# A change to a kernel

A Trainium2 kernel in Tile. Each change is traced through the code before it is run; then its result is given, and at the end why.

## The reference

~~~python
import numpy as np
def setup_inputs():
    batch, n_heads, seq, head_dim = 8, 12, 1024, 64
    return {
        "attn_weights": np.random.randn(batch, n_heads, seq, seq).astype(np.float32),
        "v": np.random.randn(batch, n_heads, seq, head_dim).astype(np.float32),
    }
def reference(attn_weights: np.ndarray, v: np.ndarray) -> np.ndarray:
    return np.einsum('bhqs,bhsd->bhqd', attn_weights, v).astype(np.float32)
import numpy as _np_drawn
_drawn = setup_inputs
def setup_inputs():
    _np_drawn.random.seed(5946337)
    return _drawn()
~~~

## The kernel

This version passes the check below.

~~~python
from contextlib import ExitStack
import concourse.bass as bass
import concourse.tile as tile
from concourse import bass_utils, mybir
from concourse.bass import ds, ts
from concourse._compat import with_exitstack
@with_exitstack
def kernel_body(
    ctx: ExitStack,
    tc: tile.TileContext,
    attn_weights: bass.AP,
    v: bass.AP,
    out: bass.AP,
):
    nc = tc.nc
    fp32 = mybir.dt.float32
    bf16 = mybir.dt.bfloat16
    PE, DVE, ACT = (getattr(mybir.EngineType, x) for x in ("PE", "DVE", "Activation"))
    B, H, Q, S = attn_weights.shape
    D = v.shape[-1]
    NH = B * H
    P = 128
    VH = 4
    VP = P // VH
    G = Q // VP // 2
    GH = G // 2
    HP = P // 2
    KW = S // (2 * P)
    SB = S // P
    VB = S // VP // SB
    NV = NH // VH
    NU = 2 * NV
    HELD_FROM = NV - 8
    BY_SYNC = NV - 4
    RING = 5
    NO = 2 * RING
    HALVED = NU - 2
    def slot(q):
        return q % NO
    attn_q = attn_weights.rearrange("b (hq four) (p r) s -> (b hq) (four p) (r s)", four=VH, p=VP)
    out_q = out.rearrange("b (hq four) (p r) d -> (b hq) (four p) (r d)", four=VH, p=VP)
    out_2 = out.rearrange("b h q d -> (b h) q d").rearrange(
        "(hq two four) (p r) d -> hq (four p) two (r d)", two=2, four=VH, p=VP
    )
    v_2 = v.rearrange("b h q d -> (b h) q d").rearrange(
        "(hq two four) (p r) d -> hq (four p) two (r d)", two=2, four=VH, p=VP
    )
    def on_dve(g):
        return g % 8 in (0, 2, 4, 5, 7)
    def count_of(g):
        return sum(on_dve(x) == on_dve(g) for x in range(g + 1))
    PER_DVE = sum(on_dve(g) for g in range(G))
    PER_ACT = G - PER_DVE
    with tc.tile_critical(no_gpsimd_drain=True):
        sem = tc.alloc_semaphore
        sb = lambda name, shape, dt: nc.alloc_sbuf_tensor(name, shape, dt).ap()
        ident = sb("ident", [P, P], fp32)
        spread = sb("spread", [P, VB, P], bf16)
        abf = [sb(f"abf{i}", [P, G, S], bf16) for i in range(2)]
        at = sb("at", [P, G, KW, P, 2], bf16)
        vr = sb("vr", [P, 2, VB, SB * D], bf16)
        vbf = sb("vbf", [P, SB, VH, D], bf16)
        ot = sb("ot", [P, GH, P], fp32)
        osb = sb("osb", [P, NO, 2 * G, D], fp32)
        v32 = osb[:, ds(NO - 2, 2)].rearrange("p n r d -> p (n r d)")
        bank = [nc.alloc_psum_tensor(f"bank{i}", [P, 512], fp32).ap() for i in range(8)]
        pt = [b.rearrange("p (k j) -> p k j", k=KW) for b in bank[:4]]
        po = bank[4:6]
        px = bank[6:8]
        s_abf = [sem(f"s_abf{i}") for i in range(2)]
        s_second = {n: sem(f"s_second{n}") for n in range(HALVED, NU)}
        s_v0, s_v = sem("s_v0"), sem("s_v")
        s_osb = [sem(f"s_osb{i}") for i in range(2)]
        s_held, s_end = sem("s_held"), sem("s_end")
        s_t = {True: sem("s_t_dve"), False: sem("s_t_act")}
        s_sp = [sem("s_sp_dve"), sem("s_sp_act")]
        s_m = [sem("s_m_dve"), sem("s_m_act")]
        s_back = sem("s_back")
        s_cp = [sem(f"s_cp{g}") for g in range(G - 4)]
        s_last = [sem("s_last_dve"), sem("s_last_act")]
        s_ot = [sem(f"s_ot{h}") for h in range(2)]
        s_vbf = [sem(f"s_vbf{h}") for h in range(2)]
        s_out, s_fin = sem("s_out"), [sem("s_fin0"), sem("s_fin1")]
        s_memset, s_const, s_vr = sem("s_memset"), sem("s_const"), sem("s_vr")
        s_half, s_free = sem("s_half"), sem("s_free")
        pe = nc.tensor
        def transpose_g(a, g, n):
            if g >= 4:
                pe.wait_ge(s_cp[g - 4], n)
            words = a[:, g].bitcast(fp32).rearrange("p (c k) -> p k c", k=KW)
            for k in range(KW):
                last = pe.matmul(
                    out=pt[g % 4][:, k],
                    lhsT=words[:, k],
                    rhs=ident,
                    is_transpose=True,
                    start=(k == 0),
                    stop=(k == KW - 1),
                )
            last.then_inc(s_t[on_dve(g)])
        def spread_v(two, banks):
            for h, ps in enumerate(banks):
                rows = ds(h * VP, VP)
                for b in range(VB):
                    last = pe.matmul(
                        out=ps,
                        lhsT=spread[rows, b],
                        rhs=vr[rows, two, b],
                        start=(b == 0),
                        stop=(b == VB - 1),
                    )
                last.then_inc(s_sp[h % 2])
        def transpose_back(parts=((0, 4, px[0]), (4, 4, px[1]))):
            for j0, jn, ps in parts:
                for j in range(jn):
                    last = pe.matmul(
                        out=ps[:, ds(j * P, P)],
                        lhsT=ot[:, j0 + j],
                        rhs=ident,
                        is_transpose=True,
                        start=(j == 0),
                        stop=(j == jn - 1),
                    )
                last.then_inc(s_back)
        def multiply(outs, h, half):
            n = 0
            for kw in range(KW):
                for par in range(2):
                    last = pe.matmul(
                        out=outs,
                        lhsT=vbf[:, 2 * kw + par, h],
                        rhs=at[:, ds(half * GH, GH), kw, ds(h * VP, VP), par],
                        start=(n == 0),
                        stop=(n == SB - 1),
                    )
                    n += 1
            return last
        def wait_both(s, n):
            for x in s:
                pe.wait_ge(x, n)
        def pe_unit(i, n, loaded, it):
            pe.wait_ge(*loaded)
            for g in range(G):
                if g == GH:
                    pe.wait_ge(s_half, n)
                transpose_g(abf[i], g, n)
            wait_both(s_ot, n)
            if i == 0:
                pe.wait_ge(s_vr, it)
                odd = pe.snap((it - 1) % 2)
                with pe.If(odd > 0):
                    spread_v(1, po + px)
                with pe.Else():
                    spread_v(0, po + px)
                wait_both(s_vbf, it * 2)
            transpose_back()
            wait_both(s_last, n)
            for hp in range(2):
                for h in range(2):
                    for half in range(2):
                        outs = po[hp][ds(half * D, D), ds(h * GH * VP, GH * VP)]
                        last = multiply(outs, 2 * hp + h, half)
                last.then_inc(s_m[hp])
        pe.wait_ge(s_const, 1 + VH)
        with nc.Fori(1, NV + 1, 1, engines=(PE,)) as it:
            loaded = pe.snap(it * 16)
            second = pe.snap(it * 2)
            first = pe.snap(second - 1)
            pe_unit(0, first, (s_abf[0], loaded), it)
            pe_unit(1, second, (s_abf[1], loaded), it)
        wait_both(s_ot, NU + 1)
        transpose_back()
        def engine(dve):
            eng = nc.vector if dve else nc.scalar
            copy = nc.vector.tensor_copy if dve else nc.scalar.copy
            per = PER_DVE if dve else PER_ACT
            e = 0 if dve else 1
            def spread_copy(h, ps, count):
                eng.wait_ge(s_sp[e], count)
                copy(
                    out=vbf[:, :, h], in_=ps.rearrange("p (k d) -> p k d", k=SB)
                ).then_inc(s_vbf[e])
            def back_copy(rows, j0, jn, ps, count):
                eng.wait_ge(s_back, count)
                return copy(
                    out=rows.rearrange("p (half j) d -> p j half d", half=2)[:, ds(j0, jn)],
                    in_=ps[:, ds(0, jn * P)].rearrange("p (j half d) -> p j half d", half=2, d=D),
                )
            def back_copies(rows, count, free=None):
                if free is not None:
                    eng.wait_ge(s_free, free)
                for k in range(2):
                    last = back_copy(rows, 4 * k, 4, px[k], count + k + 1)
                last.then_inc(s_out)
            def copy_g(g, count):
                eng.wait_ge(s_t[dve], count)
                ins = copy(
                    out=at[:, g].rearrange("c k j two -> c (k j two)"),
                    in_=bank[g % 4].bitcast(bf16),
                )
                if g < G - 4:
                    ins.then_inc(s_cp[g])
                elif g == (G - 1 if dve else G - 2):
                    ins.then_inc(s_last[e])
            def product(count):
                eng.wait_ge(s_m[e], count)
                copy(
                    out=ot.rearrange("c j (h p) -> c h j p", h=VH)[:, ds(2 * e, 2)],
                    in_=po[e].rearrange("c (h j p) -> c h j p", h=2, j=GH),
                ).then_inc(s_ot[e])
            mine = [g for g in range(G) if on_dve(g) == dve]
            def unit(n, base, rows, free):
                of_t, of_sp, of_back, of_m = base
                for g in mine:
                    copy_g(g, of_t + (n * per + count_of(g)))
                if n % 2 == 0:
                    spread_copy(e, po[e], of_sp + (n + 1))
                    spread_copy(2 + e, px[e], of_sp + (n + 2))
                if not dve:
                    back_copies(rows, of_back + 2 * n, free)
                product(of_m + (n + 1))
            un = 2 if dve else 4
            with nc.Fori(1, 2 * NV // un + 1, 1, engines=(DVE if dve else ACT,)) as it:
                base = [eng.snap(it * (un * k) - un * k) for k in (per, 1, 2, 1)]
                if not dve:
                    free = eng.snap(it + 0)
                    this = eng.snap((it - 1) % RING * 2)
                    last = eng.snap((it + (RING - 2)) % RING * 2)
                for n in range(un):
                    rows = None
                    if not dve:
                        at_slot = last + 1 if n == 0 else this + (n - 1) // 2
                        rows = osb[:, ds(at_slot, 1), ds((n - 1) % 2 * G, G)].rearrange(
                            "p one r d -> p (one r) d"
                        )
                    unit(n, base, rows, free if n == 1 and not dve else None)
            k = 1 - e
            rows = osb[:, slot(NV - 1), ds(G, G)]
            back_copy(rows, 4 * k, 4, px[k], 2 * NU + k + 1).then_inc(s_fin[k])
        nc.vector.memset(ident, 0.0).then_inc(s_memset)
        nc.vector.memset(spread, 0.0).then_inc(s_memset)
        for h in range(2):
            nc.vector.memset(ot[:, :, ds(h * HP, HP)], 0.0).then_inc(s_ot[h])
        nc.vector.wait_ge(s_v0, 16 * 4)
        nc.vector.tensor_copy(out=vr.rearrange("p two b x -> p (two b x)"), in_=v32).then_inc(s_vr, 2)
        engine(True)
        engine(False)
        pool = nc.gpsimd
        def load_attn(n):
            pieces = [(0, G)] if n < HALVED else [(0, GH), (GH, GH)]
            for g0, gn in pieces:
                pool.dma_start(
                    out=abf[n % 2][:, ds(g0, gn)].rearrange("p g s -> p (g s)"),
                    in_=attn_q[n // 2][:, ds((n % 2 * G + g0) * S, gn * S)],
                ).then_inc(s_abf[n % 2] if g0 == 0 else s_second[n], 16)
        def load_v(iv):
            pool.dma_start(
                out=vr.rearrange("p two b x -> p two (b x)"), in_=v_2[iv]
            ).then_inc(s_v, 16)
        def store(q, fours, eng, done):
            eng.wait_ge(s_out, 2 * (q + fours) + 1)
            at_slot = osb[:, ds(slot(q), fours)].rearrange("p n r d -> p n (r d)")
            eng.dma_start(
                out=out_2[q // 2] if fours == 2 else out_q[q],
                in_=at_slot if fours == 2 else at_slot[:, 0],
                **({"single_packet": True} if eng is pool else {}),
            ).then_inc(done, 16)
        def store_2(q):
            store(q, 2, pool, s_osb[q // 2 % 2] if q < HELD_FROM else s_held)
        load_attn(0)
        load_attn(1)
        pool.wait_ge(s_memset, 2)
        pool.affine_select(
            out=ident,
            in_=ident,
            compare_op=mybir.AluOpType.not_equal,
            fill=1.0,
            base=0,
            pattern=[[-1, P]],
            channel_multiplier=1,
        ).then_inc(s_const)
        for h in range(VH):
            pool.wait_ge(s_const, h + 1)
            pool.affine_select(
                out=spread[ds(h * VP, VP)],
                in_=spread[ds(h * VP, VP)],
                compare_op=mybir.AluOpType.not_equal,
                fill=1.0,
                base=0,
                pattern=[[1, VB], [-1, P]],
                channel_multiplier=VB,
            ).then_inc(s_const)
        for n in range(NU - 2):
            q, i = n // 2, n % 2
            if i == 0 and q % 2 == 1 and q + 1 < NV:
                for s in s_sp:
                    pool.wait_ge(s, 2 * q + 2)
                load_v((q + 1) // 2)
            pool.wait_ge(s_t[True], (n + 1) * PER_DVE)
            load_attn(n + 2)
            if i == 0 and q % 2 == 0 and 0 < q <= HELD_FROM:
                store_2(q - 2)
        for q in range(HELD_FROM, BY_SYNC, 2):
            store_2(q)
        pool.drain()
        v32_2 = v32.rearrange("p (two x) -> p two x", two=2)
        for two, p0, pn in ((0, 0, P), (1, 0, 96), (1, 96, 22), (1, 118, 10)):
            nc.sync.dma_start(
                out=v32_2[ds(p0, pn), two], in_=v_2[0][ds(p0, pn), two]
            ).then_inc(s_v0, 16)
        nc.sync.sem_inc(s_free, RING)
        for n in range(-2, NU - 2):
            if n + 2 < HALVED:
                nc.sync.wait_ge(s_abf[n % 2], 16 * ((n + 2) // 2 + 1))
            else:
                nc.sync.wait_ge(s_second[n + 2], 16)
            nc.sync.sem_inc(s_half)
            if n >= 0 and n % 2 == 0:
                q = n // 2
                if q % 2 == 1 and q + 1 < NV:
                    nc.sync.wait_ge(s_v, 16 * ((q + 1) // 2))
                    nc.sync.sem_inc(s_vr, 2)
                if q % 2 == 1 and 1 < q <= HELD_FROM:
                    nc.sync.wait_ge(s_osb[(q - 3) // 2 % 2], 16 * ((q - 3) // 4 + 1))
                    nc.sync.sem_inc(s_free)
        store(NV - 4, 2, nc.sync, s_end)
        store(NV - 2, 1, nc.sync, s_end)
        rows = osb[:, slot(NV - 1)].rearrange("p (u half j) d -> p u half j d", u=2, half=2)
        outs = out_q[NV - 1].rearrange("p (u half j d) -> p u half j d", u=2, half=2, j=GH)
        nc.sync.wait_ge(s_out, NU)
        nc.sync.dma_start(out=outs[:, 0], in_=rows[:, 0]).then_inc(s_end, 16)
        for k in range(2):
            nc.sync.wait_ge(s_fin[k], 1)
            js = ds(4 * k, 4)
            nc.sync.dma_start(out=outs[:, 1, :, js], in_=rows[:, 1, :, js]).then_inc(s_end, 16)
        for k in range(2):
            nc.sync.wait_ge(s_osb[k], 16 * (HELD_FROM // 4))
        nc.sync.wait_ge(s_held, 16 * (BY_SYNC - HELD_FROM) // 2)
        nc.sync.wait_ge(s_end, 16 * 5)
_INS = ['attn_weights', 'v']
_OUTS = [((8, 12, 1024, 64), 'float32')]
def kernel(**inputs):
    import numpy as _np
    import concourse.bacc as _bacc
    import concourse.tile as _tile
    from concourse import mybir as _mybir
    from concourse.bass_utils import run_bass_kernel_spmd as _run
    nc = _bacc.Bacc("TRN2", target_bir_lowering=False, num_devices=1)
    arrays, args = {}, []
    for name in _INS:
        a = _np.ascontiguousarray(inputs[name])
        if a.dtype.kind in "iu":
            a = a.astype(_np.int64)
        arrays[f"in_{name}_dram"] = a
        args.append(nc.dram_tensor(f"in_{name}_dram", a.shape, _mybir.dt.from_np(a.dtype), kind="ExternalInput").ap())
    for i, (shape, dtype) in enumerate(_OUTS):
        dt = _mybir.dt.from_np(_np.dtype(dtype))
        args.append(nc.dram_tensor(f"out_{i}_dram", shape, dt, kind="ExternalOutput").ap())
    with _tile.TileContext(nc) as tc:
        kernel_body(tc, *args)
    r = _run(nc, [arrays], core_ids=[0])
    got = tuple(r.results[0][f"out_{i}_dram"] for i in range(len(_OUTS)))
    return got[0]
~~~

## The check

Each version is built for the chip and then run in the instruction-level simulator with its race detector on. The run must end, and the outputs must be finite and agree with the reference within bounds. A version can fail by a data race, a semaphore race, a deadlock, NaN or inf, wrong values, a read of memory that it has not written, or a refusal by the build. The simulator fills memory that was never written with NaN and refuses most reads of bytes that still belong to an earlier tile. Tile gives a tile its slot at its first write; tiles of one tag take their slots in the order in which the code first writes them, while other ready work may be reordered; a deadlock over slots is found when the kernel is built. The race detector takes semaphore waits and drains, with what follows from them, as order. Queue order serves between TensorE's matmuls and transposes, except in the row-tile case below; on another engine it does not order a compute instruction's write after an earlier compute instruction's read, whatever the distance. It also counts as data races, when nothing orders them, two engines on one PSUM bank and 32-partition quadrant, reads included; two matmuls from different row tiles of one tiling mode into one bank and quadrant; and two Pool instructions in which different Q7 cores both read or both write the same 16 partitions, the cores being counted from each operand's start partition. A wait on an engine's compute instruction covers its earlier compute instructions. Most reads of SBUF or PSUM bytes last written under another tensor's name are refused, padding included.

## Change 1, to the kernel above

~~~diff
--- before.py
+++ after.py
@@ -246,6 +246,11 @@
         engine(True)
         engine(False)
         pool = nc.gpsimd
+        def load_attn_of(hq, i):
+            pool.dma_start(
+                out=abf[i].rearrange("p g s -> p (g s)"),
+                in_=attn_q[ds(hq, 1), :, ds(i * G * S, G * S)].rearrange("one p x -> (one p) x"),
+            ).then_inc(s_abf[i], 16)
         def load_attn(n):
             pieces = [(0, G)] if n < HALVED else [(0, GH), (GH, GH)]
             for g0, gn in pieces:
@@ -255,7 +260,8 @@
                 ).then_inc(s_abf[n % 2] if g0 == 0 else s_second[n], 16)
         def load_v(iv):
             pool.dma_start(
-                out=vr.rearrange("p two b x -> p two (b x)"), in_=v_2[iv]
+                out=vr.rearrange("p two b x -> p two (b x)"),
+                in_=v_2[ds(iv, 1)].rearrange("one p two x -> (one p) two x"),
             ).then_inc(s_v, 16)
         def store(q, fours, eng, done):
             eng.wait_ge(s_out, 2 * (q + fours) + 1)
@@ -265,8 +271,6 @@
                 in_=at_slot if fours == 2 else at_slot[:, 0],
                 **({"single_packet": True} if eng is pool else {}),
             ).then_inc(done, 16)
-        def store_2(q):
-            store(q, 2, pool, s_osb[q // 2 % 2] if q < HELD_FROM else s_held)
         load_attn(0)
         load_attn(1)
         pool.wait_ge(s_memset, 2)
@@ -290,18 +294,35 @@
                 pattern=[[1, VB], [-1, P]],
                 channel_multiplier=VB,
             ).then_inc(s_const)
-        for n in range(NU - 2):
-            q, i = n // 2, n % 2
-            if i == 0 and q % 2 == 1 and q + 1 < NV:
-                for s in s_sp:
-                    pool.wait_ge(s, 2 * q + 2)
-                load_v((q + 1) // 2)
+        def pool_eight(t, slot_at, four, three, done):
+            for n in range(4):
+                if n == 2:
+                    for x in s_sp:
+                        pool.wait_ge(x, four + 4)
+                    load_v(t + 1)
+                pool.wait_ge(s_t[True], three + (n + 1) * PER_DVE)
+                load_attn_of(2 * t + (n + 2) // 2, n % 2)
+                if n == 0 and slot_at is not None:
+                    pool.wait_ge(s_out, four + 1)
+                    pool.dma_start(
+                        out=out_2[ds(t - 1, 1)].rearrange("one p two x -> (one p) two x"),
+                        in_=osb[:, ds(slot_at, 2)].rearrange("p n r d -> p n (r d)"),
+                        single_packet=True,
+                    ).then_inc(done, 16)
+        pool_eight(0, None, 0, 0, None)
+        with nc.Fori(1, HELD_FROM // 4 + 1, 1, engines=(mybir.EngineType.Pool,)) as it:
+            for k in range(2):
+                t = pool.snap(it * 2 - (1 - k))
+                slot_at = pool.snap((it * 2 - (2 - k)) % RING * 2)
+                four, three = (pool.snap(it * (8 * x) - 4 * (1 - k) * x) for x in (1, PER_DVE))
+                pool_eight(t, slot_at, four, three, s_osb[k])
+        for t in range(HELD_FROM // 2 + 1, NV // 2 - 1):
+            pool_eight(t, None, 4 * t, 4 * t * PER_DVE, None)
+        for n in range(NU - 4, NU - 2):
             pool.wait_ge(s_t[True], (n + 1) * PER_DVE)
             load_attn(n + 2)
-            if i == 0 and q % 2 == 0 and 0 < q <= HELD_FROM:
-                store_2(q - 2)
         for q in range(HELD_FROM, BY_SYNC, 2):
-            store_2(q)
+            store(q, 2, pool, s_held)
         pool.drain()
         v32_2 = v32.rearrange("p (two x) -> p two x", two=2)
         for two, p0, pn in ((0, 0, P), (1, 0, 96), (1, 96, 22), (1, 118, 10)):
@@ -309,20 +330,31 @@
                 out=v32_2[ds(p0, pn), two], in_=v_2[0][ds(p0, pn), two]
             ).then_inc(s_v0, 16)
         nc.sync.sem_inc(s_free, RING)
-        for n in range(-2, NU - 2):
-            if n + 2 < HALVED:
-                nc.sync.wait_ge(s_abf[n % 2], 16 * ((n + 2) // 2 + 1))
-            else:
-                nc.sync.wait_ge(s_second[n + 2], 16)
-            nc.sync.sem_inc(s_half)
-            if n >= 0 and n % 2 == 0:
-                q = n // 2
-                if q % 2 == 1 and q + 1 < NV:
-                    nc.sync.wait_ge(s_v, 16 * ((q + 1) // 2))
-                    nc.sync.sem_inc(s_vr, 2)
-                if q % 2 == 1 and 1 < q <= HELD_FROM:
-                    nc.sync.wait_ge(s_osb[(q - 3) // 2 % 2], 16 * ((q - 3) // 4 + 1))
-                    nc.sync.sem_inc(s_free)
+        def relay(to, of, n, by=1):
+            nc.sync.wait_ge(of, n)
+            nc.sync.sem_inc(to, by)
+        def relays_of(four, eight, stored):
+            for n in range(4):
+                relay(s_half, s_abf[n % 2], four + 16 * (2 + n // 2))
+                if n == 2:
+                    relay(s_vr, s_v, eight + 16, 2)
+                    if stored is not None:
+                        relay(s_free, *stored)
+        for i in range(2):
+            relay(s_half, s_abf[i], 16)
+        relays_of(0, 0, None)
+        PAIRED = (HELD_FROM // 2 - 1) // 2
+        with nc.Fori(1, PAIRED + 1, 1, engines=(mybir.EngineType.SP,)) as it:
+            stored = nc.sync.snap(it * 16)
+            for k in range(2):
+                four, eight = (nc.sync.snap(it * (2 * x) - (1 - k) * x) for x in (32, 16))
+                relays_of(four, eight, (s_osb[k], stored))
+        for t in range(2 * PAIRED + 1, NV // 2 - 1):
+            relays_of(
+                32 * t, 16 * t, (s_osb[0], 16 * (t // 2 + 1)) if t < HELD_FROM // 2 else None
+            )
+        for n in range(HALVED - 2, NU):
+            relay(s_half, *((s_abf[n % 2], 16 * (n // 2 + 1)) if n < HALVED else (s_second[n], 16)))
         store(NV - 4, 2, nc.sync, s_end)
         store(NV - 2, 1, nc.sync, s_end)
         rows = osb[:, slot(NV - 1)].rearrange("p (u half j) d -> p u half j d", u=2, half=2)
~~~

### Trace

1. The diff, hunk by hunk.
- `load_attn_of(hq, i)`: a whole load into `abf[i]` from `attn_q` through `ds(hq, 1)`, incrementing `s_abf[i]`.
- `load_v`: source `v_2[ds(iv, 1)]` with a size-1 axis folded in; touches `vr`, `s_v`.
- `store_2` is removed.
- The Pool loop over n becomes `pool_eight`: once static for t=0, in a `Fori`, static again, then two final loads. It touches `s_sp`, `s_t`, `s_out`, `s_osb`, `abf`, `vr`, `osb`, `out_2`.
- The held stores call `store(q, 2, pool, s_held)` directly.
- The SP loop becomes `relay`/`relays_of`, a `Fori`, a static tail and a last loop over n. It touches `s_half`, `s_vr`, `s_free`, `s_abf`, `s_v`, `s_osb`, `s_second`.

2. Constants. NH=96, NV=24, NU=48, HELD_FROM=16, BY_SYNC=20, RING=5, NO=10, HALVED=46, G=16, GH=8, VB=4. PER_DVE counts g%8 in five residues over 16, which is 10.

3. Access patterns. `attn_q` steps by 4·Q·S per hq and 32·S per row, and 128·32·S is 4·Q·S, so `(one p)` folds exactly. In `v_2` and `out_2` the outer step is 8·S·D, while 128 rows span 4·S·D. Is the fold legal there? The axis has size 1, and the passing line `rows = osb[:, ds(at_slot, 1), ds((n - 1) % 2 * G, G)].rearrange("p one r d -> p (one r) d")` makes the same kind of fold across a gap. Shapes are [128, 16384] for attention, [128, 2, 2048] for v and the stores. On the SBUF side partitions stay in dim 0. The fp32 to bf16 casts are issued from Pool, where the Trainium skill's DMA page places casting DMAs.

4. Pool loads. The old trip n=4t+m waited for `(n+1)*PER_DVE`; the new wait is `three + (n + 1) * PER_DVE`, with three=40t. For t=0, m=0 that is 10, and it loads load 2 (hq 1, buffer 0). In the `Fori`, it runs 1..4 and t=2·it-1+k, so 1..8. At it=1, k=0: t=1, four=8-4=4, three=80-40=40. At it=3, k=1: t=6, four=24, three=240. At it=4, k=1: t=8, four=32, three=320. The tail `range(HELD_FROM // 2 + 1, NV // 2 - 1)` gives t=9, 10. The last t=10, m=3 waits for 440 and loads load 45 (hq 22, buffer 1). Then n=44, 45 call `load_attn(46)` and `load_attn(47)`, each in halves. Every load is issued once, in the old order.

5. `load_v`. The old call came at q=2t+1 with wait 2q+2=4t+4 for t=0..10. The new wait is `four + 4`, followed by `load_v(t + 1)`, for the same t. The last is v block 11. Its wait keeps its place before the `s_t` wait.

6. Pool stores. The old store for q-2=2t-2 waited for 4t+1; the new one waits for `four + 1`. Slot: (t-1)%5·2 gives 0 at t=1, 8 at t=5, 0 at t=6, 4 at t=8, equal to (2t-2)%10. The output row is t-1. The old semaphore was `s_osb[(t-1)%2]`, and k equals (t-1)%2. Each parity receives four increments of 16, matching the final wait for 64. q=16, 18 go to `s_held`, 32 in all. This closes for t=1..8.

7. SP relays in the steady part. Load 4t+m+2 was awaited at 16·(2t+2+m//2); the new value is `four + 16 * (2 + n // 2)` with four=32t. At it=1, k=0: 64-32=32, t=1. At it=3, k=1: 192, t=6. `s_v`: 16t+16 matches. `s_osb`: 16·it on parity k matches 16·((t-1)//2+1), e.g. t=4 waits for 32 on parity 1. PAIRED=(8-1)//2=3, so the loop covers t=1..6. The tail is `range(7, 11)`; t=7 waits `s_osb[0]` for 16·4=64, as before, and t=8..10 relay no slot. `s_free` therefore gets its old total of RING+7.

8. SP's last loop: which loads are still to be relayed? The two initial relays cover loads 0 and 1. `relays_of` runs for t=0, 1..6 and 7..10, eleven times four, covering loads 2..45. After t=10, `s_half` is 2+44=46. The remaining loads are 46 and 47. The new line reads `for n in range(HALVED - 2, NU)`, which is 44, 45, 46, 47. Here n indexes the load itself, since the value is `16 * (n // 2 + 1)` and the second case is `s_second[n]`. So n=44 waits `s_abf[0]` for 16·23=368 and n=45 waits `s_abf[1]` for 368. Both were already awaited in t=10: four=320, m=2, 3 gives 320+48=368. These waits pass at once and raise `s_half` to 47 and 48. Only afterwards do n=46, 47 wait on `s_second[46]` and `s_second[47]`, raising it to 49 and 50.

9. What consumes 47 and 48? In `pe_unit`, `if g == GH: pe.wait_ge(s_half, n)`, with first=2·it-1=47 and second=48 at it=24. Unit 47 reads `abf[0]` as filled by load 46. Its opening wait is `s_abf[0]` for 384, met by the first half alone: `.then_inc(s_abf[n % 2] if g0 == 0 else s_second[n], 16)`. For groups 8..15 the only guard was the s_half relay, raised in the old loop at n=44 after `wait_ge(s_second[46], 16)`. Now 47 is reached after load 44 only.

10. Does another path order PE after the second half's DMA? PE's other waits in the unit before `transpose_g` of group 8 are `s_cp[...]`, raised by copies of PE's own transposes. None waits on `s_second`. Does the first half's semaphore cover the second DMA? No: it is a separate, later DMA, and the Trainium skill's DMA page says that only the full completion increment of a DMA shows its data landed. SP's own wait for `s_second[46]` comes after the increment that frees PE. So PE's read of `abf[0][:, 8:16]` and the DMA write of those bytes are unordered. The same holds for `abf[1]`, load 47 and value 48.

11. Does anything earlier stop the run? Up to unit 46, s_half=46 is raised after load 45, correctly. The surplus increments are on SP's single in-order stream and give no second source. No wait requires an amount that is never reached, so no deadlock. The buffers held load 44's data, so the bytes are written under the same name; a stale read would be finite.

12. Weighing. The index algebra of the Pool and SP loops checks, but the last SP loop starts two loads early and repeats the relays of loads 44 and 45. The last two units' second halves lose their only order with the load. Wrong values would be the consequence if the stale bytes are read, but the missing order exists on every schedule, and the detector should meet it first as a data race on `abf`. The forecast is a data race.

Verdict before the run: it fails with a data race (chance of passing: 3 in 100).

### Result

The version failed with a data race.

~~~text
RaceCondition: Single-core race (core 0)
READ(abf0) without proper synchronization with prior op WRITE(abf0) that updates s_second46 to 16, but this READ only waited on s_second46 >= 0. The prior op is SDMA packets on SWDGE queue 0 (qPoolDynamic) engines 0,1,2,3,4,5,6,7,8,9,10,11,12,13,14,15 (#66 on engine 0).
Prior Instruction I-815 :  PL DMACopy out=[dt.bfloat16@abf0_set+8192:[[16384, 128], [1, 8192]]] in=[dt.float32@in_attn_weights_dram_set+96477184:[[32768, 128], [1, 8192]]] queue=qPoolDynamic mode=Copy oob_is_err=True cce_op=AluOpType.bypass single_packet=False ant_dge_precooked=False  update:S[s_second46]+=16
Current Instruction I-108 :  PE Matmult wait:S[s_cp4]>=R[PE_tmp_84] out=[dt.float32@bank0_set:[[512, 128], [1, 128]]] in=[dt.float32@ident_set:[[128, 128], [1, 128]], dt.float32@abf0_set+4096:[[8192, 128], [4, 128]]] start_tensor_calc=True stop_tensor_calc=False is_transpose=True tile_size=(128, 128) tile_position=(0, 0) 
~~~

## Trying a fix

Steps 8 to 10 found this fault. The message's WRITE is the second half of load 46, which raises `s_second46` to 16; its READ is PE's transpose from `abf0`, with `s_second46` waited on only to 0. The loop must start at `HALVED`, so that 47 and 48 follow `s_second`.

~~~diff
--- before.py
+++ after.py
@@ -354,6 +354,6 @@
                 32 * t, 16 * t, (s_osb[0], 16 * (t // 2 + 1)) if t < HELD_FROM // 2 else None
             )
-        for n in range(HALVED - 2, NU):
-            relay(s_half, *((s_abf[n % 2], 16 * (n // 2 + 1)) if n < HALVED else (s_second[n], 16)))
+        for n in range(HALVED, NU):
+            relay(s_half, s_second[n], 16)
         store(NV - 4, 2, nc.sync, s_end)
         store(NV - 2, 1, nc.sync, s_end)
~~~

Two initial relays and eleven times four give 46 increments for loads 0 to 45; the patched loop adds 47 after `s_second[46]` and 48 after `s_second[47]`, which is what PE waits for before group 8 of the last two units. The total of 48 leaves no wait unmet. The risk is a second fault hidden so far in the last units or in the final stores, whose lines the change keeps. The traced counts elsewhere agree, so a pass is likely. Chance of passing: 93 in 100.

The patched version passed the check.

The run confirms that the repeated relays of loads 44 and 45 were the fault: without them the whole check passes. The patch cures it, since the second halves' loads are again ordered before PE's reads, and adds no order beyond the passing kernel's. The loops of the change stay. The same two lines also mend load 47, whose race no message showed. The patched version was not run on a chip.

## Why change 1 failed

The rule that decides the case is that a count relayed through `s_half` orders PE only after the waits that SP has passed before raising it. The lines themselves give this, and the Trainium skill's DMA page adds that only the full completion increment shows that a DMA's data landed. Before the change, SP's trips 44 and 45 waited on `s_second[n + 2]` before each raise. A chip would be exposed to stale operands too (not run).

The trace in hindsight. Steps 8 and 9 decided it, and step 10 ruled out another order. Steps 9 and 11 are each false in one sentence. Step 9: "Now 47 is reached after load 44 only". By step 8's own count SP has by then awaited loads 0 to 45, so load 45 too; load 46's second half is still missing. Step 11: "The buffers held load 44's data". That is so of `abf[0]` only; `abf[1]` held load 45's data. The other counts hold: eleven times four relays, 368 at t=10, 384 for the opening wait, seven slot relays, four stores per parity. The pass of the patched version bears these counts out; that unit 48 on `abf[1]` had the same fault follows from the code, but no message shows it.

To carry over. When an unrolled relay loop is split into a loop, a tail and a remainder, count the increments already given and check that the remainder's first index, under its new meaning of n, is the next load not yet relayed.
